# A change to a kernel

A Trainium2 kernel in raw Bass. Each change is traced through the code before it is run; then its result is given, and at the end why.

## The inputs

From the reference program:

~~~python
D_MODEL = 1024
BATCH = 1
SEQ = 512
DEPTH = 2
N_EVEN = (DEPTH + 1) // 2
N_ODD = DEPTH // 2
NORM_EPS = 1e-6
D_FF = 4 * D_MODEL
LRU_WIDTH = D_MODEL // 2
LRU_BLOCKS = 8
LRU_BLOCK = LRU_WIDTH // LRU_BLOCKS
CONV_WIDTH = 4
LRU_C = 8.0
RWKV_WIDTH = D_MODEL // 2
RWKV_HEAD = 64
RWKV_HEADS = RWKV_WIDTH // RWKV_HEAD
DECAY_LORA = 64
AAA_LORA = 64
GATE_LORA = 128
RWKV_LN_EPS = 64e-5
RWKV_COLS = 3 * RWKV_WIDTH + DECAY_LORA + AAA_LORA + GATE_LORA
AB_IN = 2 * LRU_WIDTH + RWKV_COLS
RET_HEADS = 4
RET_QK = D_MODEL
RET_V = 2 * D_MODEL
RET_DK = RET_QK // RET_HEADS
RET_DV = RET_V // RET_HEADS
RET_CHUNK = 128
RET_EPS = 1e-6
ROPE_BASE = 10000.0
RET_IN = 2 * RET_QK + 2 * RET_V
kernel_name = "hybrid_rglru_rwkv7_retention_trunk"
~~~

The reference program's inputs, by name, type and shape:

~~~text
x: float32 [1, 512, 1024]
norm_mix_pre: float32 [2, 1024]
norm_mix_post: float32 [2, 1024]
norm_ffn_pre: float32 [2, 1024]
norm_ffn_post: float32 [2, 1024]
ffn_w_in: float32 [2, 1024, 4096]
ffn_w_out: float32 [2, 4096, 1024]
ab_w_in: float32 [1, 1024, 2816]
ab_w_out: float32 [1, 1024, 1024]
lru_conv_w: float32 [1, 4, 512]
lru_conv_b: float32 [1, 512]
lru_wa: float32 [1, 8, 64, 64]
lru_ba: float32 [1, 512]
lru_wx: float32 [1, 8, 64, 64]
lru_bx: float32 [1, 512]
lru_lambda: float32 [1, 512]
rwkv_mu: float32 [1, 1792]
rwkv_w0: float32 [1, 512]
rwkv_w2: float32 [1, 64, 512]
rwkv_a0: float32 [1, 512]
rwkv_a2: float32 [1, 64, 512]
rwkv_g2: float32 [1, 128, 512]
rwkv_k_k: float32 [1, 512]
rwkv_k_a: float32 [1, 512]
rwkv_r_k: float32 [1, 512]
rwkv_ln_w: float32 [1, 512]
rwkv_ln_b: float32 [1, 512]
ret_w_in: float32 [1, 1024, 6144]
ret_w_out: float32 [1, 2048, 1024]
~~~

## The kernel

This version passes the check below. Parts that the changes do not touch are left out, as marked.

~~~python
from contextlib import ExitStack
import numpy as np
import concourse.bass as bass
from concourse import mybir
F32 = mybir.dt.float32
F32R = mybir.dt.float32r
ALU = mybir.AluOpType
ACT = mybir.ActivationFunctionType
P = 128
D = 1024
T = 512
KT = D // P
# ... lines 13 to 17 left out
PAIRS = 4
# ... lines 19 to 22 left out
RET_DV = 512
# ... lines 24 to 26 left out
def in_chunk(pair):
    return 4 * pair if pair else 1
def out_chunk(pair):
    return 7 + 4 * pair if pair + 1 < PAIRS else 16
AG_CHUNKS = [in_chunk(pair) + 2 for pair in range(PAIRS)]
# ... lines 32 to 44 left out
(Q_W0, Q_A0, Q_KK, Q_KA, Q_RK, Q_CW, _, _, _, Q_CB, Q_BA, Q_BX, Q_LNW,
# ... lines 46 to 53 left out
SERIES = {
# ... lines 55 to 62 left out
    "key_roots": "kk_sq kk_root",
    "head_squares": "ys yc_sq ln_root",
    "copied_by_act": "z_by_token v_by_token m2_s m4_s x2_s m8_s k_by_token b_by_token po_s yz_s yx_s w1_s",
    "lru_factors": "lru_r lru_i lru_tanh lru_a lru_root gelu",
# ... lines 67 to 69 left out
    "lru_steps": "lru_iu lru_scale lru_drive lru_h ya_ready",
    "head_outputs": "yc ln_inv yn y_affine y_bonus yb_ready",
# ... lines 72 to 106 left out
def trunk_kernel(nc, x, weights, pairs, vectors, const, ret_const, out):
    with ExitStack() as ctx:
# ... lines 109 to 111 left out
        def S(name):
            name = SERIES_OF.get(name, (name,))[0]
            if name not in sems:
                sems[name] = ctx.enter_context(nc.semaphore(name))
            return sems[name]
        def nth(name, n):
            if name not in SERIES_OF:
                return S(name), n
            _, place, size = SERIES_OF[name]
            return S(name), (n - 1) * size + place + 1
        h = sb("h", [KT, T])
        f = sb("f", [KT, T])
        XH = sb("XH", [KT, T], F32R)
        XL = sb("XL", [KT, T], F32R)
# ... lines 126 to 139 left out
        sp = sb("sp", [12, PAIRS])
# ... lines 141 to 154 left out
        sum_a, sum_b = sums[:, 0, :], sums[:, 1, :]
        NORM = norm.at
        ab = Place()
        W = [ab(f"W{i}", T) for i in range(12)]
        yH, yL = ([ab(f"{n}{i}", [2, T], F32R) for i in range(2)] for n in ("yH", "yL"))
        Zt, Bt, Kt, Vt, ARB, ARK, X2, O = (ab(n, T) for n in ("Zt", "Bt", "Kt", "Vt", "ARB", "ARK", "X2", "O"))
# ... lines 161 to 195 left out
        bank = [ctx.enter_context(nc.psum_tensor(f"bank{i}", [P, T], F32)) for i in range(8)]
# ... lines 197 to 201 left out
        X = [(XH[:, kt, :], XL[:, kt, :]) for kt in range(KT)]
# ... lines 203 to 211 left out
        def pv(q, pair):
            return pp[pair % 2][:, q:q + 1]
        def size(c):
            return CHUNK // 2 if c in AG_CHUNKS else CHUNK
        def first_half_hi(act, c):
            act.wait_ge(S(f"half_loaded{c}"), 16)
            nc.scalar.activation(WH[c][:, :CHUNK // 2], raw[c][:, :CHUNK // 2], ACT.Copy).then_inc(S("half_hi"), 1)
        def second_half_hi(act, c):
            act.wait_ge(S(f"raw_loaded{c}"), 16)
            nc.scalar.activation(WH[c][:, CHUNK // 2:], raw[c][:, CHUNK // 2:], ACT.Copy).then_inc(S("w_hi"), 1)
        def first_half_lo(dve, c):
            dve.wait_ge(S("half_hi"), c + 1)
            nc.vector.tensor_tensor(WL[c][:, :CHUNK // 2], raw[c][:, :CHUNK // 2], WH[c][:, :CHUNK // 2],
                                    ALU.subtract).then_inc(S("half_lo"), 1)
        def second_half_lo(dve, c):
            dve.wait_ge(S("w_hi"), c + 1)
            nc.vector.tensor_tensor(WL[c][:, CHUNK // 2:], raw[c][:, CHUNK // 2:], WH[c][:, CHUNK // 2:],
                                    ALU.subtract).then_inc(S("w_lo"), 1)
        def split_hi(act, c):
            if c < ALL_CHUNKS:
                i, n = c % RING, size(c)
                act.wait_ge(S(f"raw_loaded{i}"), c // RING * 16 + 16)
                nc.scalar.activation(WH[i][:, :n], raw[i][:, :n], ACT.Copy).then_inc(S("w_hi"), 1)
        def split_lo(dve, c):
            if c < ALL_CHUNKS:
                i, n = c % RING, size(c)
                dve.wait_ge(S("w_hi"), c + 1)
                nc.vector.tensor_tensor(WL[i][:, :n], raw[i][:, :n], WH[i][:, :n], ALU.subtract).then_inc(S("w_lo"), 1)
# ... lines 240 to 246 left out
        def units(pe, use, banks, ws, xs, left=0, tile_ready=None, part=None):
            for b in banks if part is None or part[0] == 0 else ():
                n = use.next(b)
                if n > 1:
                    pe.wait_ge(S(f"acc_free{b}"), n - 1)
            for k, (xh, xl) in enumerate(xs):
                if part is not None and not part[0] <= k < part[1]:
                    continue
                if tile_ready:
                    tile_ready(k)
                for b, w in zip(banks, ws):
                    wh, wl = w[k]
                    first = k == (part[0] if part else 0) and b == banks[0]
                    mm = pe.matmul(bank[b][:], wh, xh, start=(k == 0), stop=False)
                    if first and left > 0:
                        mm.then_inc(S("chunk_left"), 1)
                    mm = pe.matmul(bank[b][:], wh, xl, start=False, stop=False)
                    if first and left > 1:
                        mm.then_inc(S("chunk_left"), 1)
                    mm = pe.matmul(bank[b][:], wl, xh, start=False, stop=(k == len(xs) - 1))
                    if k == len(xs) - 1:
                        mm.then_inc(S(f"acc_full{b}"), 1)
        def token_sums(pe, b, src, first, last):
            for t in range(TT):
                mm = pe.matmul(bank[b][:, t:t + 1], src[:, t * P:(t + 1) * P], ones1, start=(first and t == 0),
                               stop=(last and t == TT - 1), skip_group_check=True)
            return mm
        def spread(pe, b, src):
            for t in range(TT):
# ... lines 276 to 281 stand in the diff
            token_sums(pe, 4, sum_b, False, True).then_inc(S("pre_sums"), 1)
        def pre_spread_pe(pe, m):
            pe.wait_ge(S("pre_rstd"), m + 1)
            spread(pe, 5, pre_rstd).then_inc(S("pre_spread"), 1)
        def post_norm_pe(pe, m):
            pe.wait_ge(S("fsq_sum_a"), 3 * m + 3)
            token_sums(pe, 4, sum_a, True, False)
            pe.wait_ge(S("fsq_sum_b"), 2 * m + 2)
            token_sums(pe, 4, sum_b, False, False)
            pe.wait_ge(S("fsq"), m * KT + KT)
            token_sums(pe, 4, sq[:, KT - 1, :], False, True).then_inc(S("post_sums"), 1)
            pe.wait_ge(S("post_rstd"), m + 1)
            spread(pe, 5, post_rstd).then_inc(S("post_spread"), 1)
        def x_tiles(pe, m):
            def tile_ready(kt):
                pe.wait_ge(S("x_hi"), m * KT + kt + 1)
                pe.wait_ge(S("x_lo"), m * KT + kt + 1)
            return tile_ready
        def square_f(act, m, kt, use, b):
            act.wait_ge(S(f"acc_free{b}"), use.next(b))
            nc.scalar.activation(sq[:, kt, :], f[:, kt, :], ACT.Square).then_inc(S("fsq"), 1)
        def post_root_act(act, m):
            act.wait_ge(S("post_sums"), m + 1)
            nc.scalar.activation(post_root, bank[4][:, 0:TT], ACT.Sqrt, bias=epsc[:, 0:1],
                                 scale=1.0 / D).then_inc(S("post_root"), 1)
        def h_is_ready(eng, m, kt):
            eng.wait_ge(S("h_odd" if kt % 2 else "h_even"), m * KT // 2 + kt // 2 + 1)
        def first_high(act, kts):
            for kt in kts:
# ... lines 311 to 318 stand in the diff
                h_is_ready(act, m - 1, kt)
                nc.scalar.activation(XH[:, kt, :], h[:, kt, :], ACT.Copy,
                                     scale=gain(layer, kind, kt)).then_inc(S("x_hi"), 1)
                nc.scalar.activation(sq[:, kt, :], h[:, kt, :], ACT.Square).then_inc(S("hsq"), 1)
        def pre_root_act(act, m):
            act.wait_ge(S("pre_sums"), m + 1)
            nc.scalar.activation(pre_root, bank[4][:, 0:TT], ACT.Sqrt, bias=epsc[:, 0:1],
                                 scale=1.0 / D).then_inc(S("pre_root"), 1)
        def pre_copy_act(act, m):
            act.wait_ge(S("pre_spread"), m + 1)
            nc.scalar.activation(rB[:], bank[5][:], ACT.Copy).then_inc(S("rb_ready"), 1)
        def x_low(dve, m, layer, kind, kt):
            dve.wait_ge(S("x_hi"), m * KT + kt + 1)
            nc.vector.scalar_tensor_tensor(XL[:, kt, :], h[:, kt, :], gain(layer, kind, kt), XH[:, kt, :],
                                           ALU.mult, ALU.subtract).then_inc(S("x_lo"), 1)
        def pre_sums_dve(dve, m):
            for i in range(3):
                dve.wait_ge(S("hsq"), m * KT + 2 * i + 3)
                if i:
                    dve.wait_ge(S("hsq_sum_a"), 3 * m + i)
                nc.vector.tensor_tensor(sum_a, sum_a if i else sq[:, 0, :], sq[:, 2 * i + 2, :],
                                        ALU.add).then_inc(S("hsq_sum_a"), 1)
        def pre_sums_pool(pool, m):
            for i in range(3):
                pool.wait_ge(S("hsq"), m * KT + 2 * i + 4)
                if i:
                    pool.wait_ge(S("hsq_sum_b"), 3 * m + i)
                nc.gpsimd.tensor_tensor(sum_b, sum_b if i else sq[:, 1, :], sq[:, 2 * i + 3, :],
                                        ALU.add).then_inc(S("hsq_sum_b"), 1)
# ... lines 348 to 350 left out
        def post_sum_pool(pool, m):
            for i in range(3):
# ... lines 353 to 355 left out
                nc.gpsimd.tensor_tensor(sum_a, sum_a if i else sq[:, 0, :], sq[:, 2 * i + 2, :],
                                        ALU.add).then_inc(S("fsq_sum_a"), 1)
        def post_sum_dve(dve, m, i):
# ... lines 359 to 361 left out
            nc.vector.tensor_tensor(sum_b, sum_b if i else sq[:, 1, :], sq[:, 2 * i + 3, :],
                                    ALU.add).then_inc(S("fsq_sum_b"), 1)
        def add_to_h(ops, kt):
            ops.tensor_tensor(h[:, kt, :], h[:, kt, :], hn[:, kt % 2, :],
                              ALU.add).then_inc(S("h_odd" if kt % 2 else "h_even"), 1)
        def residual_dve(dve, m, post, pre=None):
# ... lines 368 to 370 left out
            for kt in range(KT + 1):
# ... lines 372 to 379 left out
                if kt and pre:
                    x_low(dve, m + 1, *pre, kt - 1)
# ... lines 382 to 385 left out
        def add_to_f(dve, use, b, m, first):
            n = use.next(b)
            dve.wait_ge(S(f"acc_full{b}"), n)
            if first:
                nc.vector.tensor_copy(f[:, m, :], bank[b][:]).then_inc(S(f"acc_free{b}"), 1)
            else:
                nc.vector.tensor_tensor(f[:, m, :], f[:, m, :], bank[b][:], ALU.add).then_inc(S(f"acc_free{b}"), 1)
        def ffn_pe(pe, use, c0, m, layer):
            for q in range(QUARTERS):
# ... lines 395 to 398 left out
                for j in range(0, 16, 2):
                    cj = c + j // 2
                    if q == 0 and j == 0:
                        chunk_ready(pe, cj + 1)
                        ws = [columns(cj + k // 2, k % 2) for k in range(4)]
                        ready = x_tiles(pe, m)
                        units(pe, use, range(4), ws, X, 1, ready, (0, 6))
                        pre_sums_pe(pe, m)
                        units(pe, use, range(4), ws, X, 0, ready, (6, 7))
                        pre_spread_pe(pe, m)
                        units(pe, use, range(4), ws, X, 0, ready, (7, 8))
# ... lines 410 to 413 left out
                    for k in range(2):
                        left = 0 if k else 2 if q == 0 and j == 4 else 1
                        units(pe, use, [(j + k) % 4], [columns(cj, k)], X if j < 8 else A, left,
                              a_tile if j == 8 and k == 0 else None)
            post_norm_pe(pe, m)
        def ffn_act(act, use, c0, m, layer):
            for q in range(QUARTERS):
                done = 8 * QUARTERS * layer + 8 * q
                for j in range(16):
                    b = j % 4
                    if j < 8:
                        act.wait_ge(S(f"acc_free{b}"), use.next(b))
                        nc.scalar.activation(AH[:, j, :], relu[:, j % 2, :], ACT.Square).then_inc(S("a_hi"), 1)
# ... lines 427 to 430 left out
                    if j % 2 == 0 and (q or j):
                        split_hi(act, c0 + 8 * q + j // 2 + 2)
            post_root_act(act, m)
        def ffn_dve(dve, use, c0, m, layer):
            dve.wait_ge(S("rb_ready"), m + 1)
            for q in range(QUARTERS):
                done = 8 * QUARTERS * layer + 8 * q
                for j in range(16):
# ... lines 439 to 457 left out
                    if j % 2 == 0 and (q or j):
                        split_lo(dve, c0 + 8 * q + j // 2 + 2)
        UNITS = {"k": (0, 1), "r": (0, 0), "v": (1, 0), "ax": (1, 1), "ag": (2, 0)}
        ROWS = (slice(0, C), slice(C, P))
        def in_bank(name, pair):
            if pair == 0 and name in ("k", "r"):
                return 2 if name == "k" else 7
            return 1 if name in ("r", "v") else 0
        def in_unit(pe, use, name, pair, part=(0, KT)):
            k, half = UNITS[name]
            c = in_chunk(pair) + k
            new = name in ("k", "ax", "ag")
            if new and part[0] == 0 and c != 1:
                chunk_ready(pe, c)
            units(pe, use, [in_bank(name, pair)], [columns(c, half, KT, P if name == "ag" else 2 * P)], X,
                  1 if new and part[0] == 0 and (name != "k" or pair == 0) else 0, part=part)
        def in_evac(dve, use, name, pair):
            b = in_bank(name, pair)
            n = use.next(b)
            dve.wait_ge(S(f"acc_full{b}"), n)
            if pair:
                dve.wait_ge(*nth({"r": "r_mixed", "k": "k_mixed", "v": "v_mixed", "ax": "lru_in",
                                  "ag": "ya_ready"}[name], pair))
# ... lines 481 to 497 left out
        def head_spread(pe, b, src, signal):
            for t in range(TT):
                for j, rows in enumerate(ROWS):
                    mm = pe.matmul(bank[b][rows, t * P:(t + 1) * P],
                                   src[:, 2 * t + j:2 * t + j + 1].to_broadcast([P, C]), eye,
                                   start=True, stop=True)
# ... lines 504 to 510 stand in the diff
            return ready
        def out_units(pe, use, pair, ms=range(KT)):
            c = out_chunk(pair)
            if 0 in ms:
                chunk_ready(pe, c)
            y = pair % 2
# ... lines 517 to 523 stand in the diff
                          y_tile(pe, pair) if m == 0 else None)
        def front_pe(pe, use, p):
            def need(*names):
                for name in names:
                    pe.wait_ge(*nth(name, p + 1))
            def was(*names):
                for name in names:
                    pe.wait_ge(*nth(name, p))
# ... lines 532 to 536 left out
            if p == PAIRS:
                out_units(pe, use, LAST - 1, (0,))
                was("ys")
                pe.matmul(bank[5][:], heads, Zt[:], start=True, stop=True).then_inc(S("y_sum"), 1)
                out_units(pe, use, LAST - 1, (1, 2))
                was("yc_sq")
                head_sums(pe, 6, ARK, "y_var")
                out_units(pe, use, LAST - 1, (3, 4))
# ... lines 545 to 558 stand in the diff
                low_ranks()
            else:
                low_ranks()
                was("ys")
                pe.matmul(bank[5][:], heads, Zt[:], start=True, stop=True).then_inc(S("y_sum"), 1)
                in_unit(pe, use, "k", p, (0, 3))
                was("yc_sq")
                head_sums(pe, 6, ARK, "y_var")
                in_unit(pe, use, "k", p, (3, KT))
                was("ln_inv")
                head_spread(pe, 7, lninv, "ln_spread")
            in_unit(pe, use, "r", p, (0, 4))
            need("kk_sq")
            head_sums(pe, 6, W[7], "kk_sum")
            in_unit(pe, use, "r", p, (4, KT))
            need("kk_inv")
            if p:
                was("yc")
            head_spread(pe, 5, kkinv, "kk_spread")
            in_unit(pe, use, "ax", p)
            need("rk_ready")
            if p:
                was("yn")
# ... lines 582 to 584 left out
            in_unit(pe, use, "v", p)
# ... lines 586 to 589 left out
            in_unit(pe, use, "ag", p)
            if 0 < p < LAST:
                out_units(pe, use, p - 1)
        def chunks_pe(pe, use, p):
            def need(*names):
                for name in names:
                    pe.wait_ge(*nth(name, p + 1))
# ... lines 597 to 642 left out
            by_chunk(pe, 7, W[7], Bt, "gg")
            by_chunk(pe, 6, W[7], ARB, "qq")
            need("w2_s")
            for c in range(NCH):
                cols = slice(c * C, (c + 1) * C)
                prev = slice((c - 1) * C, c * C)
                if c < NCH - 1:
                    for rows in ROWS:
                        pe.matmul(bank[3 + c % 2][rows, cols], Bt[rows, cols], W[9][rows, cols], start=True, stop=False)
# ... lines 652 to 670 left out
        def front_act(act, use, p):
            def need(*names):
                for name in names:
                    act.wait_ge(*nth(name, p + 1))
            def was(*names):
                for name in names:
                    act.wait_ge(*nth(name, p))
            def evac(name, dst, b, ready, func=ACT.Copy, **kw):
                need(name)
                nc.scalar.activation(dst[:], bank[b][:], func, **kw).then_inc(S(ready), 1)
            if p:
                was("y_heads")
                nc.scalar.activation(Zt[:], bank[2][:], ACT.Copy).then_inc(S("ys"), 1)
            if p < PAIRS:
                act.wait_ge(S(f"pp_loaded{p % 2}"), 16 * (p // 2) + 16)
                evac("lin_w", W[3], 3, "decay_rate", ACT.Sigmoid, bias=pv(Q_W0, p))
                evac("lin_a", W[4], 4, "iclr", ACT.Sigmoid, bias=pv(Q_A0, p))
            if p:
                was("yc")
                nc.scalar.activation(ARK[:], Vt[:], ACT.Square).then_inc(S("yc_sq"), 1)
                was("y_var")
# ... lines 692 to 704 stand in the diff
                    split_hi(act, 4 * p + 2)
            if p:
                was("yb_ready")
                nc.scalar.activation(yH[(p - 1) % 2][:, 1, :], Zt[:], ACT.Copy).then_inc(S("yb_hi"), 1)
            if p < PAIRS:
                split_hi(act, 4 * p + 3)
                if p:
                    was("yb_ready")
                evac("lin_g", gout, 2, "g_out")
                evac("gate_r", ARB, 3, "lru_r", ACT.Sigmoid, bias=pv(Q_BA, p))
                evac("gate_i", Bt, 4, "lru_i", ACT.Sigmoid, bias=pv(Q_BX, p))
                need("lru_r")
                nc.scalar.activation(Kt[:], ARB[:], ACT.Tanh, scale=sp[:, 10, p:p + 1]).then_inc(S("lru_tanh"), 1)
                need("lru_tanh")
                nc.scalar.activation(ARB[:], ARB[:], ACT.Exp, scale=sp[:, 11, p:p + 1]).then_inc(S("lru_a"), 1)
# ... lines 720 to 728 stand in the diff
                    act.wait_ge(*nth(name, p + 1))
            def evac(name, dst, b, ready):
                need(name)
                nc.scalar.activation(dst[:], bank[b][:], ACT.Copy).then_inc(S(ready), 1)
# ... lines 733 to 739 stand in the diff
            evac("k_turned", Kt, 7, "k_by_token")
            evac("b_turned", Bt, 5, "b_by_token")
            evac("po", W[1], 2, "po_s")
            evac("yz", W[10], 3, "yz_s")
            evac("yx", W[11], 7, "yx_s")
            evac("w1", W[7], 3, "w1_s")
            split_hi(act, 4 * p + 5)
        MIXES = {"k": (Uk, W[1], 1), "r": (Ur, W[0], 0), "v": (Uv, W[2], 2)}
        def shift_mix(dve, p, name):
# ... lines 749 to 752 left out
            nc.vector.scalar_tensor_tensor(dst[:], mixdiff[:], vec[:, mu:mu + 1], U[:, 1:T + 1], ALU.mult,
                                           ALU.add).then_inc(S(name + "_mixed"), 1)
        def front_dve(dve, use, p):
            def need(*names):
                for name in names:
                    dve.wait_ge(*nth(name, p + 1))
            def was(*names):
                for name in names:
                    dve.wait_ge(*nth(name, p))
            def conv():
                nc.vector.tensor_scalar(lax[:], Uax[:, 0:T], pv(Q_CW, p), pv(Q_CB, p), ALU.mult, ALU.add).then_inc(S("conv"), 1)
                for k in range(1, 4):
                    dve.wait_ge(S("conv"), 3 * p + k)
                    nc.vector.scalar_tensor_tensor(lax[:], Uax[:, k:k + T], pv(Q_CW + k, p), lax[:], ALU.mult,
                                                   ALU.add).then_inc(S("lru_in" if k == 3 else "conv"), 1)
            def normalized():
                was("ln_spread", "yc")
                nc.vector.tensor_tensor(O[:], Vt[:], bank[7][:], ALU.mult).then_inc(S("yn"), 1)
                was("yn")
                nc.vector.tensor_scalar(O[:], O[:], pv(Q_LNW, p - 1), pv(Q_LNB, p - 1), ALU.mult,
                                        ALU.add).then_inc(S("y_affine"), 1)
                was("y_affine", "bonus")
                nc.vector.tensor_tensor(O[:], O[:], bonus[:], ALU.add).then_inc(S("y_bonus"), 1)
                was("y_bonus", "g_out")
                nc.vector.tensor_tensor(Zt[:], O[:], gout[:], ALU.mult).then_inc(S("yb_ready"), 1)
            def yb_low():
                was("yb_ready", "yb_hi")
                nc.vector.tensor_tensor(yL[(p - 1) % 2][:, 1, :], Zt[:], yH[(p - 1) % 2][:, 1, :],
                                        ALU.subtract).then_inc(S("yb_lo"), 1)
            def head_centred():
                was("ys", "y_sum")
                nc.vector.scalar_tensor_tensor(Vt[:], bank[5][:], -1.0 / C, Zt[:], ALU.mult,
                                               ALU.add).then_inc(S("yc"), 1)
            def head_inverse():
                was("ln_root")
                nc.vector.reciprocal(lninv[:], lnroot[:]).then_inc(S("ln_inv"), 1)
            def adds(*ms):
                for m in ms:
                    add_to_f(dve, use, out_bank(m, p - 1), m, p == 1)
            if p == PAIRS:
                last = [out_bank(m, LAST - 1) for m in range(KT)]
# ... lines 794 to 809 left out
            nc.vector.tensor_tensor_scan(W[5][:], cst[:, K_RESET:K_RESET + T], W[3][:], 0.0, ALU.mult,
                                         ALU.add).then_inc(S("cumlog"), 1)
# ... lines 812 to 814 left out
            nc.vector.tensor_scalar(X2[:], W[4][:], -1.0, pv(Q_KA, p), ALU.add, ALU.mult).then_inc(S("k_factor"), 1)
# ... lines 816 to 820 left out
            need("kk_sum")
            nc.vector.tensor_scalar(kkm[:], bank[6][:, 0:8], 1e-24, None, ALU.max).then_inc(S("kk_floor"), 1)
            need("k_factor", "k_mixed")
            nc.vector.scalar_tensor_tensor(X2[:], X2[:], 1.0, W[1][:], ALU.add, ALU.mult).then_inc(S("k_new"), 1)
            need("k_new", "dec_inv", "kk_sum")
# ... lines 826 to 833 stand in the diff
            nc.vector.tensor_tensor(Rd[:], W[0][:], W[8][:], ALU.mult).then_inc(S("rd_ready"), 1)
            need("cumlog_before")
            nc.vector.scalar_tensor_tensor(W[3][:], W[0][:], pv(Q_RK, p), X2[:], ALU.mult,
                                           ALU.mult).then_inc(S("rk_ready"), 1)
            nc.vector.tensor_copy(PC[:], chunked(W[8])[:, :, C - 1]).then_inc(S("pc_ready"), 1)
            need("kk_spread")
            nc.vector.scalar_tensor_tensor(W[11][:], W[1][:], pv(Q_KK, p), bank[5][:], ALU.mult,
# ... lines 841 to 850 left out
            if p:
                was("gate_i")
# ... lines 853 to 858 left out
            split_lo(dve, 4 * p + 3)
            in_evac(dve, use, "v", p)
            need("b_ready")
            shift_mix(dve, p, "v")
            need("rk_sum", "v_mixed")
            nc.vector.tensor_tensor(bonus[:], W[2][:], bank[7][:], ALU.mult).then_inc(S("bonus"), 1)
# ... lines 865 to 891 stand in the diff
                    dve.wait_ge(*nth(name, p + 1))
            def add(dst, a, b, name, ready):
                need(name)
                nc.vector.tensor_tensor(dst[:], a[:], bank[b][:], ALU.add).then_inc(S(ready), 1)
            def masked(dst, b, k, name, ready):
                need(name)
                nc.vector.tensor_tensor(chunked(dst), chunked(bank[b]), table(k), ALU.mult).then_inc(S(ready), 1)
            def copied(dst, b, name, ready):
                need(name)
                nc.vector.tensor_copy(dst[:], bank[b][:]).then_inc(S(ready), 1)
# ... lines 902 to 918 stand in the diff
            masked(ARB, 5, K_LE, "arb_t", "arb")
            need("ipt")
            add(W[5], W[4], 2, "sol_t", "sol_s")
            copied(W[9], 4, "w2", "w2_s")
            need("gg")
            nc.vector.tensor_tensor(chunked(W[11]), chunked(bank[7]), table(K_EYE2), ALU.add).then_inc(S("g_s"), 1)
            need("rd_ready")
            add(W[10], Rd, 6, "qq", "q_s")
# ... lines 927 to 932 left out
            split_lo(dve, 4 * p + 5)
        def chunks_pool(pool, p):
            pool.wait_ge(*nth("nt", p + 1))
            nc.gpsimd.tensor_tensor(chunked(W[4]), chunked(W[0]), table(K_EYE2), ALU.add).then_inc(S("e1"), 1)
            pool.wait_ge(*nth("e2_s", p + 1))
            pool.wait_ge(*nth("po_ts", p + 1))
            nc.gpsimd.tensor_tensor(chunked(W[4]), chunked(W[9]), table(K_EYE2), ALU.add).then_inc(S("ipt"), 1)
        def front_pool(pool, p):
            if p and p + 1 < PAIRS:
                pool.wait_ge(*nth("y_affine", p))
# ... lines 943 to 950 left out
        def last_out_act(act, use):
            for m in range(KT):
                square_f(act, 0, m, use, out_bank(m, LAST))
            split_hi(act, FFN0_CHUNK + 1)
            post_root_act(act, 0)
        def last_out_dve(dve, use):
            for m in range(KT):
                add_to_f(dve, use, out_bank(m, LAST), m, False)
                if m in (4, 6):
                    post_sum_dve(dve, 0, m // 2 - 2)
            split_lo(dve, FFN0_CHUNK + 1)
        def ab_uses(use):
            for j in range(2):
                use.next(j)
            for p in range(PAIRS):
                for name in UNITS:
                    use.next(in_bank(name, p))
                for m in range(KT if p else 0):
                    use.next(out_bank(m, p - 1))
        def ret_out_banks(hd):
            return [2, 3, 4, 5, 0, 1, 6, 7] if hd == RET_LAST else [2, 3, 4, 5] * 2
        def ret_pe(pe, use, m):
            for hd in range(RET_HEADS):
# ... lines 974 to 978 left out
                if hd == 0:
                    chunk_ready(pe, c + 1)
                    ready = x_tiles(pe, m)
                    units(pe, use, [0, 1, 6, 7], cols, X, 1, ready, (0, 6))
                    pre_sums_pe(pe, m)
                    units(pe, use, [0, 1, 6, 7], cols, X, 0, ready, (6, 7))
                    pre_spread_pe(pe, m)
                    units(pe, use, [0, 1, 6, 7], cols, X, 0, ready, (7, 8))
                    pe.wait_ge(S("rb_ready"), m + 1)
                else:
                    chunk_ready(pe, c)
                    units(pe, use, [0, 1], cols[0:2], X, 1)
                    chunk_ready(pe, c + 1)
                    pe.wait_ge(S("y_ready"), n4)
                    units(pe, use, [6], cols[2:3], X, 1)
                    units(pe, use, [7], cols[3:4], X)
# ... lines 995 to 1013 left out
                def gate(E):
# ... lines 1015 to 1017 left out
                    units(pe, use, [E % 2], [columns(cg, E % 2)], X, 1 if E % 2 == 0 else 0)
# ... lines 1019 to 1044 left out
                token_sums(pe, 6, sum_a, True, False)
                pe.wait_ge(S("ysq_ready"), n4 + 4)
                token_sums(pe, 6, ysq[:, 1, :], False, True).then_inc(S("ysq_used"), 1)
# ... lines 1048 to 1055 left out
                if 0 < hd < RET_LAST:
                    for j in range(KT):
# ... lines 1058 to 1062 left out
                        units(pe, use, [banks[j]], [columns(co, j % 4, 4, T)], B[(hd - 1) % 2], 1 if j % 4 == 0 else 0,
                              b_tile(hd - 1) if j == 0 else None)
                if hd == RET_LAST:
                    for half in range(2):
# ... lines 1067 to 1069 left out
                        ws = [columns(co, j % 4, 4, T) + columns(co + 1, j % 4, 4, T) for j in js]
                        for own in range(2):
                            chunk_ready(pe, co + own)
                            for i, j in enumerate(js):
                                if half == 0 and own == 0:
                                    pe.wait_ge(S("y_gated"), n4 + j + 1)
                                units(pe, use, [banks[j]], [ws[i]], xs, 1 if i == 0 else 0,
                                      b_tile(hd - 1 + own) if half == 0 and i == 0 else None, (4 * own, 4 * own + 4))
            post_norm_pe(pe, m)
        def ret_act(act, use, m):
            for hd in range(RET_HEADS):
# ... lines 1081 to 1085 left out
                if hd:
                    split_hi(act, c + 2)
                for i in range(2):
                    for k in range(2):
                        act.wait_ge(S("qk_rotated"), n4 + 2 * i + k + 1)
                        nc.scalar.activation(qkH[here][i][:, k, :], qk[here][i][:, k, :], ACT.Copy).then_inc(S("qk_hi"), 1)
                    if i == 0:
                        split_hi(act, c + 3)
                split_hi(act, c + 4)
                split_hi(act, c + 5)
                act.wait_ge(S("v_full"), hd + 1)
                for t in range(TT):
                    nc.scalar.activation(VH[:, t, :], bank[2 + t][:], ACT.Copy,
                                         scale=pre_rstd[:, t:t + 1]).then_inc(S("v_hi"), 1)
# ... lines 1100 to 1103 left out
                for J in range(TT):
                    at = slice(SC_AT[J], SC_AT[J] + T - J * P)
                    act.wait_ge(S("decayed"), n4 + J + 1)
                    nc.scalar.activation(SH[:, at], Sc[:, at], ACT.Copy).then_inc(S("s_hi"), 1)
                split_hi(act, c + 6)
                gate(1)
                for E in range(4):
# ... lines 1111 to 1113 left out
                    nc.scalar.activation(ysq[:, E % 2, :], bank[2 + E][:], ACT.Square).then_inc(S("ysq_ready"), 1)
                gate(2)
                act.wait_ge(S("ysq_used"), hd + 1)
                nc.scalar.activation(post_root, bank[6][:, 0:TT], ACT.Sqrt, bias=epsc[:, 0:1],
                                     scale=1.0 / RET_DV).then_inc(S("y_root"), 1)
                split_hi(act, c + 7)
                gate(3)
                for E in range(4):
                    act.wait_ge(S("y_ready"), n4 + E + 1)
                    nc.scalar.activation(BH[here][:, E, :], yv[here][:, E, :], ACT.Copy).then_inc(S("y_hi"), 1)
                if hd == 0:
                    continue
                split_hi(act, c + 8)
                if hd < RET_LAST:
                    for b in ret_out_banks(hd):
                        use.next(b)
                    split_hi(act, c + 9)
                    continue
                for j in range(KT):
                    square_f(act, m, j, use, ret_out_banks(hd)[j])
                    if j in (1, 3, 5):
                        split_hi(act, c + 9 + j // 2)
            post_root_act(act, m)
        def ret_dve(dve, use, m):
# ... lines 1138 to 1143 left out
            for hd in range(RET_HEADS):
# ... lines 1145 to 1147 left out
                if hd:
                    split_lo(dve, c + 2)
# ... lines 1150 to 1154 left out
                for i, dst in enumerate(qk[here]):
# ... lines 1156 to 1169 left out
                    nc.vector.tensor_tensor(dst[:, 1, :], rt[:, 2, :], rt[:, 3, :], ALU.add).then_inc(S("qk_rotated"), 1)
                    if i == 0:
                        qk_low(0)
                        split_lo(dve, c + 3)
                qk_low(1)
                split_lo(dve, c + 4)
                split_lo(dve, c + 5)
# ... lines 1177 to 1195 left out
                split_lo(dve, c + 6)
# ... lines 1197 to 1208 left out
                split_lo(dve, c + 7)
# ... lines 1210 to 1223 left out
                split_lo(dve, c + 8)
                banks = ret_out_banks(hd)
                for j in range(KT):
                    add_to_f(dve, use, banks[j], j, hd == 1)
                    if hd < RET_LAST:
                        if j == 5:
                            split_lo(dve, c + 9)
                        continue
                    if j in (1, 3):
                        split_lo(dve, c + 9 + j // 2)
                    if j in (4, 6):
                        post_sum_dve(dve, m, j // 2 - 2)
                if hd == RET_LAST:
                    split_lo(dve, c + 11)
        block = ctx.enter_context(nc.Block())
        @block.sync
        def _(sync):
# ... lines 1241 to 1251 left out
            sync.dma_start(cst[:], const).then_inc(S("const_loaded"), 16)
# ... lines 1253 to 1261 left out
        def _(pool):
# ... lines 1263 to 1274 left out
            for m in range(4):
# ... lines 1276 to 1281 left out
                if m == 1:
                    for hd in range(RET_HEADS):
                        pool.wait_ge(S("ysq_ready"), 4 * hd + 2)
                        nc.gpsimd.tensor_tensor(sum_a, ysq[:, 0, :], ysq[:, 1, :], ALU.add).then_inc(S("ysq_summed"), 1)
                        pool.wait_ge(S("ysq_ready"), 4 * hd + 3)
                        pool.wait_ge(S("ysq_summed"), 2 * hd + 1)
                        nc.gpsimd.tensor_tensor(sum_a, sum_a, ysq[:, 0, :], ALU.add).then_inc(S("ysq_summed"), 1)
        @block.tensor
        def _(pe):
            use = Count()
            pe.wait_ge(S("vec_loaded"), 16)
            pe.wait_ge(S("ones_ready"), 1)
            first = [columns(0, 0), columns(0, 1)]
# ... lines 1295 to 1302 stand in the diff
            ret_pe(pe, use, 2)
            ffn_pe(pe, use, FFN1_CHUNK, 3, 1)
        @block.scalar
        def _(act):
            use = Count()
            act.wait_ge(S("eps"), 2)
            act.wait_ge(S("vec_loaded"), 16)
# ... lines 1310 to 1324 stand in the diff
            nc.scalar.activation(lora[0:C, :], lora[0:C, :], ACT.Tanh).then_inc(S("lora_ready"), 1)
            act.wait_ge(S("lora_mixed"), 2)
            nc.scalar.activation(gate_in[:], gate_in[:], ACT.Sigmoid).then_inc(S("lora_ready"), 1)
            mixers_ab(act, use, front_act, chunks_act)
            ab_uses(use)
            last_out_act(act, use)
            for m, run, c0, layer, kind in ((1, ffn_act, FFN0_CHUNK, 0, 2), (2, ret_act, RET_CHUNK0, 1, 0),
                                            (3, ffn_act, FFN1_CHUNK, 1, 2)):
                pre_tiles_act(act, m, layer, kind)
                split_hi(act, c0 + 2)
                pre_root_act(act, m)
# ... lines 1336 to 1341 left out
        def _(dve):
            use = Count()
            V = nc.vector
            dve.wait_ge(S("vec_loaded"), 16)
            V.memset(ones1, 1.0).then_inc(S("ones_ready"), 1)
# ... lines 1347 to 1383 stand in the diff
                n = use.next(j)
                dve.wait_ge(S(f"acc_full{j}"), n)
                V.tensor_tensor(U[:, 1:], bank[j][:], rB[:], ALU.mult).then_inc(S(f"acc_free{j}"), 1)
                dve.wait_ge(S(f"acc_free{j}"), n)
                if j:
                    dve.wait_ge(S("lora_mixed"), 1)
                V.tensor_tensor(mixdiff[:], U[:, 0:T], U[:, 1:T + 1], ALU.subtract).then_inc(S("lora_diff"), 1)
                dve.wait_ge(S("lora_diff"), j + 1)
                V.scalar_tensor_tensor(dst[:], mixdiff[:], vec[:, V_MU_LORA + j:V_MU_LORA + j + 1], U[:, 1:T + 1],
                                       ALU.mult, ALU.add).then_inc(S("lora_mixed"), 1)
# ... lines 1394 to 1397 left out
            for m, c0, layer, kind, post, pre in ((1, FFN0_CHUNK, 0, 2, (0, 3), (1, 0)), (2, RET_CHUNK0, 1, 0, (1, 1), (1, 2)),
                                                  (3, FFN1_CHUNK, 1, 2, (1, 3), None)):
                pre_sums_dve(dve, m)
                split_lo(dve, c0 + 2)
# ... lines 1402 to 1494 left out
~~~

## The check

Each version is built for the chip and then run in the instruction-level simulator with its race detector on. The run must end, and the outputs must be finite and agree with the reference within bounds. A version can fail by a data race, a semaphore race, a deadlock, NaN or inf, wrong values, a read of memory that it has not written, or a refusal by the build. The simulator fills memory that was never written with NaN and refuses most reads of bytes that still belong to an earlier tile.

## Change 1, to the kernel above

~~~diff
--- before.py
+++ after.py
@@ -276,6 +276,10 @@
                 mm = pe.transpose(bank[b][:, t * P:(t + 1) * P], src[:, t:t + 1].to_broadcast([P, P]), eye)
             return mm
         def pre_sums_pe(pe, m):
+            if m == 0:
+                pe.wait_ge(S("hsq_first"), 1)
+                token_sums(pe, 4, sum_a, True, True).then_inc(S("pre_sums"), 1)
+                return
             pe.wait_ge(S("hsq_sum_a"), 3 * m + 3)
             token_sums(pe, 4, sum_a, True, False)
             pe.wait_ge(S("hsq_sum_b"), 3 * m + 3)
@@ -311,8 +315,8 @@
                 if kt % 2 == 0:
                     act.wait_ge(S(f"x_loaded{kt // 2}"), 16)
                 nc.scalar.activation(XH[:, kt, :], h[:, kt, :], ACT.Copy, scale=gain(0, 0, kt)).then_inc(S("x_hi"), 1)
-        def first_squares(act):
-            for kt in range(KT):
+        def first_squares(act, kts):
+            for kt in kts:
                 nc.scalar.activation(sq[:, kt, :], h[:, kt, :], ACT.Square).then_inc(S("hsq"), 1)
         def pre_tiles_act(act, m, layer, kind):
             for kt in range(KT):
@@ -504,7 +508,7 @@
             mm.then_inc(S(signal), 1)
         LAST = PAIRS - 1
         def out_bank(m, pair):
-            return m % 4 if pair == LAST else (1, 0, 3, 4)[m % 4] if pair == LAST - 1 else (m + 1) % 2
+            return (2, 5, 6, 7, 0, 1, 3, 4)[m] if pair == LAST else (1, 0, 3, 4)[m % 4] if pair == LAST - 1 else (m + 1) % 2
         def y_tile(pe, pair):
             def ready(k):
                 pe.wait_ge(S("yb_lo" if k else "ya_lo"), pair + 1)
@@ -517,7 +521,7 @@
             ws = [[wtile(c, k, m * P, D) for k in range(2)] for m in range(KT)]
             ys = [(yH[y][:, k, :], yL[y][:, k, :]) for k in range(2)]
             if pair == LAST:
-                units(pe, use, range(4), ws[:4], ys, 1, y_tile(pe, pair))
+                units(pe, use, [out_bank(m, pair) for m in range(4)], ws[:4], ys, 1, y_tile(pe, pair))
             for m in ms:
                 if pair < LAST or m >= 4:
                     units(pe, use, [out_bank(m, pair)], [ws[m]], ys, 1 if m == 0 and pair < LAST - 1 else 0,
@@ -545,14 +549,12 @@
                 was("ln_inv")
                 head_spread(pe, 7, lninv, "ln_spread")
                 out_units(pe, use, LAST - 1, (5, 6, 7))
+                was("yn")
                 out_units(pe, use, LAST)
                 return
             if p == 0:
                 pe.wait_ge(S("half_lo"), 2)
-                in_unit(pe, use, "k", 0, (0, 2))
-                pe.wait_ge(S("const_loaded"), 16)
-                pre_spread_pe(pe, 0)
-                in_unit(pe, use, "k", 0, (2, 4))
+                in_unit(pe, use, "k", 0, (0, 4))
                 chunk_ready(pe, 1)
                 in_unit(pe, use, "k", 0, (4, KT))
                 pe.wait_ge(S("lora_ready"), 1)
@@ -692,13 +694,17 @@
                 nc.scalar.activation(lnroot[:], bank[6][:, 0:8], ACT.Sqrt, bias=epsc[:, 1:2],
                                      scale=1.0 / C).then_inc(S("ln_root"), 1)
             if p < PAIRS:
+                if p == 0:
+                    need("k_mixed")
+                    nc.scalar.activation(W[7][:], W[1][:], ACT.Square, scale=pv(Q_KK, p)).then_inc(S("kk_sq"), 1)
                 need("cumlog")
                 nc.scalar.activation(W[9][:], W[5][:], ACT.Exp, scale=EXP_HALF).then_inc(S("dec_inv"), 1)
                 nc.scalar.activation(W[8][:], W[5][:], ACT.Exp, scale=-EXP_HALF).then_inc(S("dec"), 1)
                 need("cumlog_before")
                 nc.scalar.activation(W[10][:], W[6][:], ACT.Exp, scale=-EXP_HALF).then_inc(S("dec_before"), 1)
-                need("k_mixed")
-                nc.scalar.activation(W[7][:], W[1][:], ACT.Square, scale=pv(Q_KK, p)).then_inc(S("kk_sq"), 1)
+                if p:
+                    need("k_mixed")
+                    nc.scalar.activation(W[7][:], W[1][:], ACT.Square, scale=pv(Q_KK, p)).then_inc(S("kk_sq"), 1)
                 need("kk_floor")
                 nc.scalar.activation(kkroot[:], kkm[:], ACT.Sqrt).then_inc(S("kk_root"), 1)
                 if p:
@@ -720,9 +726,13 @@
                 nc.scalar.activation(Kt[:], Kt[:], ACT.Sqrt).then_inc(S("lru_root"), 1)
                 need("lru_scale")
                 nc.scalar.activation(Uag[:], Uag[:], ACT.Gelu_apprx_tanh).then_inc(S("gelu"), 1)
-                need("ya_ready")
-                nc.scalar.activation(yH[p % 2][:, 0, :], Bt[:], ACT.Copy).then_inc(S("ya_hi"), 1)
-                split_hi(act, 4 * p + 4)
+                if p in FILLED:
+                    ya_high(act, p)
+                    split_hi(act, 4 * p + 4)
+        FILLED = range(1, LAST)
+        def ya_high(act, p):
+            act.wait_ge(*nth("ya_ready", p + 1))
+            nc.scalar.activation(yH[p % 2][:, 0, :], Bt[:], ACT.Copy).then_inc(S("ya_hi"), 1)
         def chunks_act(act, use, p):
             def need(*names):
                 for name in names:
@@ -733,7 +743,11 @@
             evac("z_turned", Zt, 7, "z_by_token")
             evac("v_turned", Vt, 2, "v_by_token")
             evac("m2", W[9], 3, "m2_s")
+            if p not in FILLED:
+                split_hi(act, 4 * p + 4)
             evac("m4", W[11], 3, "m4_s")
+            if p not in FILLED:
+                ya_high(act, p)
             evac("x2", X2, 5, "x2_s")
             evac("m8", W[8], 3, "m8_s")
             need("ya_lo")
@@ -826,8 +840,7 @@
             nc.vector.tensor_tensor(W[7][:], X2[:], W[9][:], ALU.mult).then_inc(S("kd_ready"), 1)
             need("kk_root")
             nc.vector.reciprocal(kkinv[:], kkroot[:]).then_inc(S("kk_inv"), 1)
-            if p:
-                split_lo(dve, 4 * p + 2)
+            split_lo(dve, 4 * p + 2)
             in_evac(dve, use, "r", p)
             shift_mix(dve, p, "r")
             need("dec", "r_mixed")
@@ -865,27 +878,32 @@
             need("lru_i", "lru_in")
             nc.vector.tensor_tensor(Bt[:], Bt[:], lax[:], ALU.mult).then_inc(S("lru_iu"), 1)
             in_evac(dve, use, "ag", p)
-            out = 0 < p < LAST
             need("lru_a", "lru_root")
             nc.vector.scalar_tensor_tensor(Kt[:], ARB[:], 1.0, Kt[:], ALU.add, ALU.mult).then_inc(S("lru_scale"), 1)
-            if out:
+            if p in FILLED:
                 adds(0)
-            need("lru_scale", "lru_iu")
+                lru_drive(dve, p)
+                adds(1)
+                lru_scan(dve, p)
+                adds(2)
+                ya_out(dve, p)
+                adds(3)
+                ya_low(dve, p)
+                adds(4, 5, 6, 7)
+        def lru_drive(dve, p):
+            dve.wait_ge(*nth("lru_scale", p + 1))
+            dve.wait_ge(*nth("lru_iu", p + 1))
             nc.vector.tensor_tensor(Kt[:], Kt[:], Bt[:], ALU.mult).then_inc(S("lru_drive"), 1)
-            if out:
-                adds(1)
-            need("lru_drive")
+        def lru_scan(dve, p):
+            dve.wait_ge(*nth("lru_drive", p + 1))
             nc.vector.tensor_tensor_scan(Bt[:], ARB[:], Kt[:], 0.0, ALU.mult, ALU.add).then_inc(S("lru_h"), 1)
-            if out:
-                adds(2)
-            need("lru_h", "gelu")
+        def ya_out(dve, p):
+            dve.wait_ge(*nth("lru_h", p + 1))
+            dve.wait_ge(*nth("gelu", p + 1))
             nc.vector.tensor_tensor(Bt[:], Bt[:], Uag[:], ALU.mult).then_inc(S("ya_ready"), 1)
-            if out:
-                adds(3)
-            need("ya_hi", "ya_ready")
+        def ya_low(dve, p):
+            dve.wait_ge(*nth("ya_hi", p + 1))
             nc.vector.tensor_tensor(yL[p % 2][:, 0, :], Bt[:], yH[p % 2][:, 0, :], ALU.subtract).then_inc(S("ya_lo"), 1)
-            if out:
-                adds(4, 5, 6, 7)
         def chunks_dve(dve, use, p):
             def need(*names):
                 for name in names:
@@ -902,17 +920,24 @@
             masked(W[0], 5, K_D16T, "azb_t", "nt")
             masked(W[1], 6, K_D16, "azb", "nn")
             masked(O, 6, K_O, "azb", "o")
-            split_lo(dve, 4 * p + 4)
+            if p not in FILLED:
+                lru_drive(dve, p)
+                lru_scan(dve, p)
             copied(W[10], 4, "m2_t", "m2_ts")
             masked(W[8], 7, K_LT, "azk_t", "azk")
             masked(ARK, 2, K_LE, "ark_t", "ark")
+            if p not in FILLED:
+                ya_out(dve, p)
             copied(W[3], 4, "m4_t", "m4_ts")
             need("e1")
             add(W[5], W[4], 6, "e2", "e2_s")
             need("e2_s")
             add(W[2], W[5], 2, "e4", "e4_s")
+            if p not in FILLED:
+                ya_low(dve, p)
             need("e4_s")
             add(W[0], W[2], 6, "e8", "dt_s")
+            split_lo(dve, 4 * p + 4)
             copied(W[9], 4, "po_t", "po_ts")
             need("po_s")
             add(W[3], W[1], 6, "po2", "po2_s")
@@ -1295,8 +1320,11 @@
             pe.wait_ge(S("half_lo"), 1)
             units(pe, use, [0, 1], first, X, 1, x_tiles(pe, 0), (0, 4))
             chunk_ready(pe, 0)
-            units(pe, use, [0, 1], first, X, 0, x_tiles(pe, 0), (4, KT))
+            units(pe, use, [0, 1], first, X, 0, x_tiles(pe, 0), (4, 6))
             pre_sums_pe(pe, 0)
+            units(pe, use, [0, 1], first, X, 0, x_tiles(pe, 0), (6, KT))
+            pe.wait_ge(S("const_loaded"), 16)
+            pre_spread_pe(pe, 0)
             mixers_ab(pe, use, front_pe, chunks_pe)
             last_out_pe(pe, use)
             ffn_pe(pe, use, FFN0_CHUNK, 1, 0)
@@ -1310,15 +1338,17 @@
             act.wait_ge(S("sp_abs"), 1)
             nc.scalar.activation(sp[:, 2, :], sp[:, 1, :], ACT.Exp, scale=-1.0).then_inc(S("sp_exp"), 1)
             first_high(act, (0, 1))
+            first_squares(act, (0,))
             first_half_hi(act, 0)
+            first_squares(act, (1,))
             first_high(act, (2, 3))
             second_half_hi(act, 0)
             first_high(act, (4, 5, 6, 7))
+            first_squares(act, (2, 3, 4, 5, 6, 7))
             first_half_hi(act, 1)
             second_half_hi(act, 1)
-            first_squares(act)
+            pre_root_act(act, 0)
             split_hi(act, 2)
-            pre_root_act(act, 0)
             pre_copy_act(act, 0)
             nc.scalar.activation(epsc[:, 2:3], epsc[:, 0:1], ACT.Sigmoid).then_inc(S("sigmoid_table"), 1)
             act.wait_ge(S("lora_mixed"), 1)
@@ -1347,37 +1377,43 @@
             lam = vec[:, V_LAM:V_LAM + PAIRS]
             V.tensor_scalar(sp[:, 0, :], lam, -1.0, 0.0, ALU.mult, ALU.max).then_inc(S("sp_max"), 1)
             V.scalar_tensor_tensor(sp[:, 1, :], lam, -1.0, lam, ALU.mult, ALU.max).then_inc(S("sp_abs"), 1)
-            for kt in (0, 1):
-                x_low(dve, 0, 0, 0, kt)
-            first_half_lo(dve, 0)
-            for kt in (2, 3):
-                x_low(dve, 0, 0, 0, kt)
-            second_half_lo(dve, 0)
-            for kt in (4, 5, 6, 7):
-                x_low(dve, 0, 0, 0, kt)
-            first_half_lo(dve, 1)
-            second_half_lo(dve, 1)
             steps = [0]
             def step(ins):
                 ins.then_inc(S("sp_step"), 1)
                 steps[0] += 1
                 dve.wait_ge(S("sp_step"), steps[0])
+            def power_step(k):
+                step(V.scalar_tensor_tensor(sp[:, 7, :], sp[:, 7, :], 1.0 / k, sp[:, 6, :], ALU.add, ALU.mult))
             dve.wait_ge(S("sp_exp"), 1)
             step(V.tensor_scalar(sp[:, 3, :], sp[:, 2, :], 2.0, None, ALU.add))
             step(V.reciprocal(sp[:, 4, :], sp[:, 3, :]))
             step(V.tensor_tensor(sp[:, 5, :], sp[:, 4, :], sp[:, 2, :], ALU.mult))
             step(V.tensor_tensor(sp[:, 6, :], sp[:, 5, :], sp[:, 5, :], ALU.mult))
             step(V.tensor_scalar(sp[:, 7, :], sp[:, 6, :], 1.0 / 15, None, ALU.mult))
-            for k in (13, 11, 9, 7, 5, 3):
-                step(V.scalar_tensor_tensor(sp[:, 7, :], sp[:, 7, :], 1.0 / k, sp[:, 6, :], ALU.add, ALU.mult))
+            for k in (13, 11, 9):
+                power_step(k)
+            for kt in (0, 1):
+                x_low(dve, 0, 0, 0, kt)
+            for k in (7, 5, 3):
+                power_step(k)
             step(V.scalar_tensor_tensor(sp[:, 8, :], sp[:, 7, :], 1.0, sp[:, 5, :], ALU.add, ALU.mult))
+            first_half_lo(dve, 0)
             dve.wait_ge(S("sp_max"), 1)
             step(V.scalar_tensor_tensor(sp[:, 9, :], sp[:, 8, :], 2.0, sp[:, 0, :], ALU.mult, ALU.add))
             step(V.tensor_scalar(sp[:, 10, :], sp[:, 9, :], LRU_C / 2, None, ALU.mult))
             step(V.tensor_scalar(sp[:, 11, :], sp[:, 9, :], -LRU_C, None, ALU.mult))
+            for kt in (2, 3):
+                x_low(dve, 0, 0, 0, kt)
+            second_half_lo(dve, 0)
+            for kt in (4, 5, 6, 7):
+                x_low(dve, 0, 0, 0, kt)
             pre_sums_dve(dve, 0)
-            split_lo(dve, 2)
+            dve.wait_ge(S("hsq_sum_a"), 3)
+            dve.wait_ge(S("hsq_sum_b"), 3)
+            V.tensor_tensor(sum_a, sum_a, sum_b, ALU.add).then_inc(S("hsq_first"), 1)
+            first_half_lo(dve, 1)
             pre_rstd_dve(dve, 0)
+            second_half_lo(dve, 1)
             dve.wait_ge(S("edge_zero"), 4)
             dve.wait_ge(S("rb_ready"), 1)
             for j, (U, dst) in enumerate(((Ur, lora), (Uk, gate_in))):
~~~

### Trace

1. Hunks in order.
 - `pre_sums_pe`: m == 0 waits `hsq_first`, one `token_sums` of sum_a into bank 4.
 - `first_squares` takes a tile list (sq, `hsq`).
 - `out_bank` for LAST becomes (2, 5, 6, 7, 0, 1, 3, 4).
 - `out_units` uses that table for m 0 to 3.
 - `front_pe`: `was("yn")` added before the LAST output; the p == 0 spread moves out.
 - `front_act`: `kk_sq` moves ahead for p == 0 (W[1], W[7]).
 - `ya_hi` and `split_hi(4p+4)` move into the chunk phase for p = 0 and 3.
 - `front_dve`: `split_lo(2)` moves in; the LRU tail is cut into functions (Kt, Bt, ARB, Uag, yL).
 - `chunks_dve`: the tail is placed for p = 0 and 3; `split_lo(4p+4)` moves after `e8`.
 - Start-up of PE, Act and DVE is reordered (x_hi, hsq, half_hi, w_hi, sp, `hsq_first`).

2. Start-up sums. Act squares tiles 0, 1, then 2 to 7, so `hsq` counts 1 to 8 in tile order. Each square follows the `first_high` that waits on the matching `x_loaded`. DVE adds sq 0, 2, 4, 6 and Pool adds sq 1, 3, 5, 7. DVE then waits `S("hsq_sum_a"), 3` and `S("hsq_sum_b"), 3` before writing sum_a with `hsq_first`. PE reads sum_a only after `pe.wait_ge(S("hsq_first"), 1)`. All operands of that add are in SBUF on DVE, which is legal, and both writers are waited for.

3. Could the start-up lock? PE waits `hsq_first` between tiles 0 to 5 and 6 to 7. DVE reaches it after sp steps, x_low 0 to 7 and the halves of chunk 0; these need `sp_exp`, `x_hi`, `half_hi` 1 and `w_hi` 1, all issued by Act before it first waits on PE (`pre_root`). Then `pre_rstd` needs `pre_root` from Act; DVE's preceding `first_half_lo(1)` needs `half_hi` 2, which Act issues before `pre_root`. The spread into bank 5 needs `const_loaded`, and that wait moved along with it. No cycle appears.

4. Chunk counters. `w_hi` is 1 for chunk 0, 2 for chunk 1, 3 for `split_hi(2)`. `w_lo` order remains 0, 1, 2, 3: `split_lo(2)` now sits after `kk_inv` at p = 0 and before `split_lo(dve, 4 * p + 3)`. PE first needs chunk 2 at "ax", after `kk_inv`. `kk_inv` needs `kk_sum`, issued within "r" of chunk 1, so chunk 2 is not needed for it. This order holds.

5. `kk_sq` at p = 0. Act now blocks on `k_mixed` before making `dec_inv`. DVE's printed first need of `dec_inv` comes after `need("k_factor", "k_mixed")`, so DVE mixes k without it. The series `"kk_sq kk_root"` keeps its order. The evacuation of k lies in lines left out.

6. Delayed LRU tail, p = 0. DVE issues nt, nn, o, then `lru_drive` (Kt) and `lru_scan` (Bt from ARB, Kt), and later `ya_out`. Does Act overwrite Kt or Bt first? Act does m2, `split_hi(4)`, m4, `ya_high`, x2, m8, then `need("ya_lo")`, and only then `evac("k_turned", Kt, ...)` and `evac("b_turned", Bt, ...)`. DVE's `masked(ARB, 5, ...)` comes after `ya_out`, which waited on `lru_h`. `ya_low` waits `ya_hi`, which follows `ya_ready`. DVE stands at `ya_low` after e4, which needs m4 products Act has already evacuated by then. The `lru_steps` series stays in order, since iu and scale precede drive, h and ya_ready in each pair; p = 1 and 2 keep the old interleaving. Uag is protected in `in_evac` by `ya_ready`.

7. `split_lo(4p+4)` now follows `e8`, and still precedes `split_lo(4p+5)`. Chunk 4 is first wanted by "k" of pair 1, chunk 16 by the LAST output, both after the chunk phase.

8. LAST output, writes into banks 2, 5, 6, 7. Banks 5 and 6 have had no `use` in the printed AB code, so `units` does not wait when n = 1. Bank 2's last reader is the copy to Zt, closed by `was("ys")`. Bank 5's reader makes `yc`, which precedes `yc_sq`, waited. Bank 6's reader makes `ln_root`, which precedes `ln_inv`, waited. Bank 7's reader makes `yn`, closed by the new `was("yn")`. For banks 0, 1, 3, 4, pair 2 counted uses (1, 0, 3, 4), and `acc_free` n − 1 guards them. Act's counts go through the same `out_bank`, so `square_f` waits for the right n.

9. Who next touches those banks? The output for m = 7 is in bank 4. After the outputs, `post_root_act(act, 0)` reads `bank[4][:, 0:TT]`, so `post_norm_pe(pe, 0)` writes bank 4. Its first lines are `pe.wait_ge(S("fsq_sum_a"), 3 * m + 3)` and `token_sums(pe, 4, sum_a, True, False)`. For m = 0 that is fsq_sum_a ≥ 3. The third sum_a addition consumes `sq[:, 2 * i + 2, :]` with i = 2, tile 6. Tile 6's square waits `acc_free3`, the evacuation of m = 6.

10. Does anything in that chain include the evacuation of m = 7? DVE order in `last_out_dve` is add m = 6, `post_sum_dve` i = 1, then add m = 7, whose operand is `bank[4][:]`. That read signals `acc_free4`, awaited by `square_f` for m = 7, which yields `fsq` 8. PE waits `fsq` ≥ 8 only for the third `token_sums`. The second wait, fsq_sum_b ≥ 2, comes from the DVE instruction before the add of m = 7. So the first and second `token_sums` write columns 0 to 3 of bank 4 with no order against DVE's read of all 512 columns, in the same partitions. Before the change LAST used banks 0 to 3, so this collision could not arise.

11. Could a hidden line close it? The body of `last_out_pe` and Pool's wait lines in `post_sum_pool` are left out. The diff touches neither, and the earlier banks gave neither a reason to wait on bank 4. Retention puts bank 4 at j = 2, whose square is inside sum_a, so there the same function is ordered. The Trainium skill says PSUM must be guarded by bank and quadrant between TensorE writes and VectorE reads, and that the hardware does not arbitrate.

12. Ranking. Steps 2 to 8 show no fault in the printed lines. The bank 4 overlap in steps 9 and 10 has no ordering edge on any schedule, so the race detector should report it even if simulated timing happens to let DVE read first. The forecast is a data race on bank 4 between the post-norm sums and the evacuation of output tile 7.

Verdict before the run: it fails with a data race (chance of passing: 10 in 100).

### Result

The version failed with a data race.

~~~text
PsumBankConflict: PSUM bank conflict (core 0): PE WRITE(bank4) and the earlier DVE READ(bank4) both use PSUM bank 4, partitions 0-31, and nothing orders them: the earlier instruction is DVE instruction #375 and engine PE is only synchronized with DVE instructions through #373.
Prior Instruction I-11259 : DVE TensorTensor wait:S[acc_full4]>=3 out=[dt.float32@f_set+3584:[[4096, 128], [1, 512]]] in=[dt.float32@f_set+3584:[[4096, 128], [1, 512]], dt.float32@bank4_set:[[512, 128], [1, 512]]] op=AluOpType.add  update:S[acc_free4]++1
Current Instruction I-3862 :  PE Matmult wait:S[fsq_sum_a]>=3 out=[dt.float32@bank4_set:[[512, 128], [1, 1]]] in=[dt.float32@vec_set+82:[[83, 128], [1, 1]], dt.float32@sums_59_set:[[1024, 128], [1, 128]]] start_tensor_calc=True stop_tensor_calc=False tile_size=(128, 128) tile_position=(0, 0) 
~~~

## Trying a fix

Steps 9 and 10 found it: the Matmult is the first `token_sums` after `fsq_sum_a` 3, and DVE #375, `acc_full4` 3, is the add of m = 7. The table in `out_bank` must place bank 4 no later than tile 6, whose evacuation the sums already await.

~~~diff
--- before.py
+++ after.py
@@ -509,5 +509,5 @@
         LAST = PAIRS - 1
         def out_bank(m, pair):
-            return (2, 5, 6, 7, 0, 1, 3, 4)[m] if pair == LAST else (1, 0, 3, 4)[m % 4] if pair == LAST - 1 else (m + 1) % 2
+            return (2, 5, 6, 7, 0, 1, 4, 3)[m] if pair == LAST else (1, 0, 3, 4)[m % 4] if pair == LAST - 1 else (m + 1) % 2
         def y_tile(pe, pair):
             def ready(k):
~~~

Tile 6 now leaves bank 4. Its square waits for `acc_free4`, and the third addition into `sum_a` reads that square, so the post-norm sums follow the evacuation. Tile 7 leaves bank 3, whose next unit waits for `acc_free3`. Each bank keeps one use in this output, and all engines call `out_bank`, so the counts stand. What remains is a second fault that the first one hid, in start-up or the delayed tail; steps 2 to 8 make it unlikely. Chance of passing: 88 in 100.

The patched version passed the check.

The pass confirms that the new table orders every bank-4 access that the check saw, and that it hid no second fault; the patched version was not run on a chip. It cures the fault by placement, with no added wait. The wait for pair 2's tile 7 to leave bank 4 now stands before the PE write of tile 6 instead of tile 7. The Pool wait that ties the third addition to tile 6's square is in lines left out; the failing run's message supports it, since PE was synchronized through DVE #373, which by the printed order is the add of m = 6. With the first table, a wait for `acc_free4` to reach 3 before the first `token_sums` at m = 0 would also order the two; that was not run.

## Why change 1 failed

The rule is in the Trainium skill's PSUM page: a TensorE write and a VectorE access to one bank and quadrant must be guarded by semaphore, since the hardware does not arbitrate. A chip would raise `PSUM_COLLISION` if they overlap; no chip run shows whether they do. The earlier `m % 4` kept the LAST output out of bank 4.

The trace in hindsight. The forecast was right. Steps 9 and 10 decided it and hold. Steps 9 to 11 rested partly on the omitted body of `last_out_pe` and the omitted wait lines of `post_sum_pool`; the message settles that neither closes the gap. Step 5 left the evacuation of k open. The patched version, unchanged there, passed the simulator.

To carry over. When output tiles move to other PSUM banks, find the next writer of each bank and check that some chain of waits and program order puts it after that tile's evacuation; a wait on a sum over earlier tiles' squares does not by itself cover a later tile's.
